# A change to a kernel

A Trainium2 kernel in raw Bass. Each change is traced through the code before it is run; then its result is given, and at the end why.

## The inputs

From the reference program:

~~~python
D_MODEL = 1024
BATCH = 1
SEQ = 1024
DEPTH = 1
DEC_BATCH = 8
DEC_SEQ = 4
PAST_LEN = 8192
PAGE_SIZE = 128
D_MIX = D_MODEL
D_POOL = D_MIX // 4
POOL_WINDOWS = (2, 4, 8, 16)
N_POOL_GROUPS = len(POOL_WINDOWS)
POOL_GW = D_POOL // N_POOL_GROUPS
POOL_BUF = max(POOL_WINDOWS) - 1
D_SSM = D_MIX - D_POOL
SSM_HEADDIM = 64
SSM_HEADS = D_SSM // SSM_HEADDIM
SSM_GROUPS = 2
SSM_HPG = SSM_HEADS // SSM_GROUPS
SSM_STATE = 128
CONV_W = 4
CONV_DIM = D_SSM + 2 * SSM_GROUPS * SSM_STATE
CHUNK = 128
D_IN = D_POOL + D_SSM + CONV_DIM + SSM_HEADS
N_MEM = 256
MEM_HEADS = 4
MEM_HD = D_MODEL // MEM_HEADS
D_FF = 2816
EPS = 1e-6
kernel_name = 'hybrid_pool_ssd_macaron_decode_step'
~~~

The reference program's inputs, by name, type and shape:

~~~text
x_prompt: float32 [1, 1024, 1024]
x_sample: float32 [8, 4, 1024]
mem_prompt: float32 [1, 256, 1024]
cache_mem_k: float32 [1, 8, 256, 4, 256]
cache_mem_v: float32 [1, 8, 256, 4, 256]
state_pool: float32 [1, 8, 15, 256]
state_conv: float32 [1, 8, 3, 1280]
state_ssm: float32 [1, 8, 12, 64, 128]
g_ffn1: float32 [1, 1024]
w1_gate: float32 [1, 1024, 2816]
w1_up: float32 [1, 1024, 2816]
w1_down: float32 [1, 2816, 1024]
g_mix: float32 [1, 1024]
w_in: float32 [1, 1024, 2316]
conv_w: float32 [1, 4, 1280]
conv_b: float32 [1, 1280]
dt_bias: float32 [1, 12]
a_log: float32 [1, 12]
d_skip: float32 [1, 12]
ssm_norm: float32 [1, 768]
w_pool: float32 [1, 4, 64, 64]
pool_scale: float32 [1, 256]
w_out: float32 [1, 1024, 1024]
g_mem: float32 [1, 1024]
w_mem_k: float32 [1, 1024, 1024]
w_mem_v: float32 [1, 1024, 1024]
g_xq: float32 [1, 1024]
w_xq: float32 [1, 1024, 1024]
w_xo: float32 [1, 1024, 1024]
g_ffn2: float32 [1, 1024]
w2_gate: float32 [1, 1024, 2816]
w2_up: float32 [1, 1024, 2816]
w2_down: float32 [1, 2816, 1024]
g_final: float32 [1024]
~~~

## The kernel

This version passes the check below. Parts that the changes do not touch are left out, as marked.

~~~python
from contextlib import ExitStack
import concourse.bass as bass
from concourse import mybir
F32 = mybir.dt.float32
F32R = mybir.dt.float32r
I32 = mybir.dt.int32
ALU = mybir.AluOpType
ACT = mybir.ActivationFunctionType
AX = mybir.AxisListType
P = 128
D = 1024
KT = D // P
SEQ = 1024
NB = 8
SL = 4
NS = NB * SL
T = SEQ + NS
TN = T // 3
NT = 3
LASTP = SEQ - 2 * TN
DFF = 2816
FT = DFF // P
CHUNKS = FT // 2
EPS = 1e-6
D_POOL, D_SSM, CONV_DIM, HEADS, HD, ST = 256, 768, 1280, 12, 64, 128
# ... lines 26 to 28 left out
YT = D_SSM // P
# ... lines 30 to 35 left out
G1, GMIX, GMEM, GXQ, GF2, GFIN, CW, CB, GSSM, PSC = 0, 8, 16, 24, 32, 40, 48, 88, 98, 104
NPAR = 106
U_K, U_V, U_F1, U_IN, U_OUT, U_XQ, U_XO, U_F2 = 0, 8, 16, 82, 100, 108, 116, 124
U_END = U_F2 + 3 * FT
# ... lines 40 to 45 stand in the diff
def cols(n):
    return slice(n * TN, (n + 1) * TN)
def bc(ap, shape):
    return ap.to_broadcast(shape)
def build(nc, A, O):
    ctx = ExitStack()
    with ctx:
# ... lines 53 to 63 left out
        def sb(name, reg, off, shape, dt=F32):
            return nc.alloc_sbuf_tensor_at(name, list(shape), dt, offset=at[reg] + off)
# ... lines 66 to 68 left out
        w_hi = sb("w_hi", "WH", 0, [P, 6, 1024], F32R)
        w_lo = sb("w_lo", "WL", 0, [P, 6, 1024], F32R)
        w_raw = sb("w_raw", "WR", 0, [P, 3, 1024])
        sq = sb("sq", "MID", 0, [P, KT, TN])
        hf = sb("hf", "MID", 11264, [P, KT, TN])
        mid_hi = sb("mid_hi", "MID", 22528, [P, 2, T], F32R)
        mid_lo = sb("mid_lo", "MID", 30976, [P, 2, T], F32R)
        gate = sb("gate", "MID", 39424, [P, 2, TN])
        prod = sb("prod", "MID", 42240, [P, 2, TN])
# ... lines 78 to 90 left out
        ones = const("ones", [P, P])
# ... lines 92 to 136 left out
            t = sb(name, "HH", ho[0], shape)
# ... lines 138 to 157 left out
            t = sb(name, "HL", so[0], shape, dt)
# ... lines 159 to 171 left out
        ser = [sb(f"ser{i}", "HH", 10240 + 448 * i, [P, NTT, HEADS]) for i in range(7)]
# ... lines 173 to 187 left out
        pm = [sb("pm0", "C", diag_at, [P, 2, P]), sb("pm1", "C", upper_at, [P, 2, P])]
# ... lines 189 to 195 stand in the diff
        def sem(name):
            return ctx.enter_context(nc.semaphore(name))
        w_dma = [sem(f"w_dma{i}") for i in range(3)]
        w_hid, w_ready, kv_used = sem("w_hid"), sem("w_ready"), sem("kv_used")
# ... lines 200 to 202 left out
        tr_ready, tr_act, tr_dve = sem("tr_ready"), sem("tr_act"), sem("tr_dve")
# ... lines 204 to 211 stand in the diff
        act_c = sem("act_c")
        pool_c = sem("pool_c")
        p_ready, p_free = sem("p_ready"), sem("p_free")
        s_spill = sem("s_spill")
        s_back = [sem(f"s_back{n}") for n in range(NT)]
# ... lines 217 to 244 left out
                                              sem("b_e"), sem("b_v"))
# ... lines 246 to 252 stand in the diff
        wv = {n: kview(n) for n in ("w1_gate", "w1_up", "w1_down", "w2_gate", "w2_up", "w2_down", "w_in", "w_out",
# ... lines 254 to 261 left out
        def norm_banks(v, n):
            return (bank[1], bank[1]) if v == 2 and n < 2 else (bank[6], bank[7])
        block = ctx.enter_context(nc.Block())
        def wait_used(eng, w, i):
# ... lines 266 to 281 left out
                f = 0 if w < U_IN - 6 else 1
# ... lines 283 to 289 stand in the diff
        def _(eng):
            def unit(w, ring, src):
                wait(eng, w_ready, w - 2)
                dst = w_raw[:, ring, :].rearrange("p (a b) -> p a b", a=src.shape[1])
                eng.dma_start(dst, src).then_inc(w_dma[ring], 16)
# ... lines 295 to 298 left out
            eng.dma_start(parrow[GFIN:GFIN + KT, :], A["g_final"].rearrange("(r c) -> r c", c=P)).then_inc(s_par, 16)
# ... lines 300 to 321 left out
            def ffn_units(u0, name, i):
                for j in range(6):
# ... lines 324 to 326 left out
                    if j < 4:
                        first = (2 * i + j // 2) * P
# ... lines 329 to 432 left out
            for n in range(NT):
                eng.dma_start(x[:, :, cols(n)], x_spill[:, :, cols(n)]).then_inc(s_back[n], 16)
            unit(U_XO + 7, (U_XO + 7) % 3, wv["w_xo"][:, :, 7 * P:8 * P])
            with eng.Fori(0, CHUNKS) as i:
                ffn_units(U_F2, "w2", i)
            yp = O["y_prompt"].rearrange("a (t p) d -> p (a t) d", p=P)
            for t in range(9):
# ... lines 440 to 451 stand in the diff
            eng.wait_ge(s_hout, 16)
# ... lines 453 to 455 left out
        def _(eng):
            def lo(w, slot, ring):
                eng.wait_ge(w_hid, w + 1)
                eng.tensor_tensor(w_lo[:, slot, :], w_raw[:, ring, :], w_hi[:, slot, :].bitcast(F32), ALU.subtract)\
                   .then_inc(w_ready, 1)
# ... lines 461 to 463 left out
            def norm_lo(v, n, src=None, k0=0, half=4, off=0):
                w = 3 * v + n
                eng.wait_ge(n_hi, 2 * w + 1)
                s = hf[:, 0:half, :] if src is None else src[:, 0:half, cols(n)]
                eng.tensor_tensor(h_lo[:, off:off + half, cols(n)], s,
                                  h_hi[:, off:off + half, cols(n)].bitcast(F32), ALU.subtract).then_inc(n_lop, 1)
            eng.memset(ones[:, :], 1.0).then_inc(s_const, 1)
# ... lines 471 to 476 left out
            eng.affine_select(out=below[:, :], in_=ones[:, :], compare_op=ALU.is_gt, fill=0.0, base=0,
                              pattern=[[-1, P]], channel_multiplier=1).then_inc(s_const, 1)
            for p in range(U_K // 2, U_F1 // 2 + 2):
                lo_pair(2 * p)
# ... lines 481 to 507 stand in the diff
            eng.iota(ramp_i[:, :], pattern=[[1, PBUF]], base=1, channel_multiplier=0).then_inc(s_wpz, 1)
            eng.wait_ge(s_wdtr, 1)
            eng.tensor_tensor(wdt_lo[:, :, :], wdt[:, :, :], wdt_hi[:, :, :].bitcast(F32), ALU.subtract)\
# ... lines 511 to 513 left out
            eng.wait_ge(z_ready, 6 * NT)
# ... lines 515 to 517 left out
            def link(ins):
                c[0] += 1
                ins.then_inc(pool_c, 1)
                eng.wait_ge(pool_c, c[0])
# ... lines 522 to 603 left out
            body = ffn_loop(U_F2, 1)
# ... lines 605 to 608 left out
        def _(eng):
            c = [0]
            def hi_unit(u0, j, i):
                w = u0 + j
                slot, ring = w % 6, w % 3
                if isinstance(i, int) and w + 6 * i >= U_END:
                    return
                wait_used(eng, w - 6, i)
                eng.wait_ge(w_dma[ring], 32 * i + 16 * (w // 3 + 1))
                eng.activation(w_hi[:, slot, :], w_raw[:, ring, :], ACT.Copy).then_inc(w_hid, 1)
            def hi_pair(w):
                hi_unit(w, 0, 0)
                hi_unit(w, 1, 0)
            def link(ins):
# ... lines 623 to 633 stand in the diff
                k = slice(H * half, H * half + H)
                s = hf[:, k, :] if src is None else src[:, k, cols(n)]
                eng.activation(h_hi[:, off + H * half:off + H * half + H, cols(n)], s, ACT.Copy).then_inc(n_hi, 1)
# ... lines 637 to 644 left out
            eng.activation(mem_hi[:, :, :], memf[:, :, :], ACT.Copy).then_inc(mem_a, 1)
# ... lines 646 to 672 left out
            norm_hi(0, 0, 1)
            norm_sq(0, 2, x)
            for n in (1, 2):
# ... lines 676 to 711 stand in the diff
            pj = 0
            for pair in range(9):
                hi_pair(U_IN + 4 + 2 * pair)
                if pair == 7:
                    eng.wait_ge(pmix, 2)
                    for i in range(2):
                        for n in range(NT):
                            eng.wait_ge(pmm, 3 * i + n + 1)
                            eng.activation(pool_out[:, i, cols(n)], bank[(6, 7)[(3 * i + n) % 2]][:, 0:TN],
                                           ACT.Copy, scale=par[:, PSC + i:PSC + i + 1]).then_inc(po_hi, 1)
                for n in range(NT):
                    if pair == 5:
                        eng.wait_ge(dt_raw, n + 1)
                        wait(eng, dt_ready, n - 1)
                        eng.activation(dtT[n % 2][0:HEADS, 0:DT_TILES[n][1]],
                                       bank[(4, 7, 6)[n]][0:HEADS, 0:DT_TILES[n][1]], ACT.Copy).then_inc(dt_copied, 1)
                    for mm in range(2):
                        m = 2 * pair + mm
                        src = bank[pj % 4]
                        eng.wait_ge(p_ready, pj + 1)
                        if pair < 5:
                            dst = pre[mm]
# ... lines 734 to 738 left out
                            ins = eng.activation(dst[:, a:a + w], src[:, 0:w], ACT.Copy)
                            if n == 2:
                                eng.activation(fresh[:, mm, 0:24].rearrange("p (b t) -> p b t", t=3),
                                               src[:, LASTP:TN].rearrange("p (b t) -> p b t", t=SL)[:, :, 1:], ACT.Copy)
                                ins = eng.activation(
# ... lines 744 to 885 left out
            for i in range(NHT):
# ... lines 887 to 899 left out
                if i == S_OUT:
                    eng.wait_ge(b_v, NB)
                    eng.activation(o_s[:, 0:512], bank[3][0:NS, :], ACT.Copy).then_inc(b_o, 1)
# ... lines 903 to 910 left out
            split_norm(4, F_X1 + 24 + 12, U_F2 + 2)
            for half in range(2):
                norm_hi(4, 2, half)
# ... lines 914 to 929 stand in the diff
            def link(ins):
                c[0] += 1
                ins.then_inc(dve_c, 1)
                eng.wait_ge(dve_c, c[0])
                return ins
# ... lines 935 to 944 stand in the diff
                ms, y, s = nrm[:, 0, 0:3], nrm[:, 1, 0:3], nrm[:, 2, 0:3]
                link(eng.tensor_scalar(ms, norm_banks(v, n)[0][:, 0:3], 1.0 / width, EPS, ALU.mult, ALU.add))
                newton(ms, y, s)
                wait(eng, n_bc, w)
                eng.tensor_tensor(diag[:, :].rearrange("p (a b) -> p a b", a=3),
                                  bc(ident[:, :].unsqueeze(1), [P, 3, P]), bc(y.unsqueeze(2), [P, 3, P]), ALU.mult)\
                   .then_inc(n_rs, 1)
            def norm_hf(v, n, k, g, src, dst=None, K=KT):
                w = 3 * v + n
                if k == 0:
                    eng.wait_ge(n_bc, w + 1)
                    if dst is None:
                        wait(eng, n_lop, w)
                        wait(eng, n_lod, w)
                out = hf[:, k, :] if dst is None else dst[:, k, cols(n)]
                ins = eng.scalar_tensor_tensor(out=out, in0=src[:, k, cols(n)], scalar=par[:, g + k:g + k + 1],
                                               in1=norm_banks(v, n)[1][:, P:P + TN], op0=ALU.mult, op1=ALU.mult)
                if k % (K // 2) == K // 2 - 1:
                    ins.then_inc(n_hf, 1)
            def norm_lo(v, n, src=None, H=4, off=0):
                w = 3 * v + n
                eng.wait_ge(n_hi, 2 * w + 2)
                s = hf[:, H:2 * H, :] if src is None else src[:, H:2 * H, cols(n)]
                o = slice(off + H, off + 2 * H)
                eng.tensor_tensor(h_lo[:, o, cols(n)], s, h_hi[:, o, cols(n)].bitcast(F32), ALU.subtract)\
                   .then_inc(n_lod, 1)
# ... lines 971 to 993 left out
            def kv_evac(dst, base_):
                eng.wait_ge(kv_used, 8 * (base_ + 1))
                for h in range(2):
                    eng.tensor_copy(dst[:, 1, 512 * h:512 * h + 512], bank[2 + h][:, :]).then_inc(kv_dve, 1)
# ... lines 998 to 1001 left out
            for g in range(4):
                t, h = divmod(g, 2)
# ... lines 1004 to 1029 stand in the diff
                xc = x[:, m, cols(n)]
# ... lines 1031 to 1071 stand in the diff
            eng.wait_ge(s_stT, 1)
            link(eng.tensor_copy(convT[:, :, :, :].rearrange("p m b t -> p (m b t)"), bank[5][:, 0:240]))
# ... lines 1074 to 1083 left out
            def conv(m):
# ... lines 1085 to 1092 left out
                for k in range(4):
# ... lines 1094 to 1098 left out
                    else:
                        eng.scalar_tensor_tensor(out=d[:, 0:SEQ], in0=pc[:, k:k + SEQ], scalar=wk, in1=d[:, 0:SEQ],
                                                 op0=ALU.mult, op1=ALU.add)
                        ins = eng.scalar_tensor_tensor(out=ds_, in0=ps[:, :, k:k + SL], scalar=wk, in1=ds_,
# ... lines 1103 to 1197 left out
            for q_ in range(STEPS):
# ... lines 1199 to 1206 left out
                for g in range(2):
                    eng.wait_ge(e_done, 3 * q_ + g if q_ else 1)
                    e3 = ew[0:M, g * HG * M:(g + 1) * HG * M].rearrange("p (h l) -> p h l", h=HG)
# ... lines 1210 to 1220 stand in the diff
                eng.wait_ge(yd_ready, q_ + 1)
# ... lines 1222 to 1248 left out
                for j in range(YT):
# ... lines 1250 to 1253 left out
                    ins = eng.scalar_tensor_tensor(out=xs[:, j, tok], in0=xs[:, j, tok], scalar=dskip[:, j:j + 1],
                                                   in1=ps, op0=ALU.mult, op1=ALU.add)
                link(ins)
                if q_ == 0:
# ... lines 1258 to 1271 left out
                    for j in range(YT):
                        eng.wait_ge(s_h0s, j + 1)
                        for half in range(2):
                            eng.wait_ge(s_h0st, 2 * j + half + 1)
                            hb = h0[:, 4 * half:4 * half + 4, j, :]
                            eng.tensor_tensor(hb, hb, bank[(2, 3, 5, 6)[2 * (j % 2) + half]][:, :]
                                              .rearrange("p (b n) -> p b n", b=4), ALU.add).then_inc(s_h0n, 1)
# ... lines 1279 to 1281 left out
            for k in range(YT):
                norm_hf(2, 1, k, GSSM, xs, dst=xs, K=YT)
            eng.wait_ge(po_hi, 7)
            eng.tensor_tensor(h_lo[:, 0:2, :], pool_out[:, :, :], h_hi[:, 0:2, :].bitcast(F32), ALU.subtract)\
# ... lines 1286 to 1291 stand in the diff
            norm_lo(2, 2, src=xs, H=3, off=2)
            def add_out(p0, back, v, g):
                def add(group, n, four):
                    for c_ in four:
# ... lines 1296 to 1300 left out
                        link(eng.tensor_tensor(xc, xc, bank[j % 4][:, 0:TN], ALU.add))
                        eng.sem_inc(p_free, 1)
                        eng.sem_inc(f_x, 1)
# ... lines 1304 to 1320 stand in the diff
                    norm_hf(v, 2, k, g, x)
                norm_lo(v, 2)
# ... lines 1323 to 1375 left out
            eng.tensor_tensor(h_lo[:, :, SEQ:T], bank[7][:, 0:256].rearrange("p (j t) -> p j t", j=KT),
                              h_hi[:, :, SEQ:T].bitcast(F32), ALU.subtract).then_inc(a_ol, 1)
# ... lines 1378 to 1398 stand in the diff
            def three(out, a_hi, a_lo, b_hi, b_lo, first, last):
# ... lines 1400 to 1414 stand in the diff
                eng.wait_ge(n_rs, w + 1)
                wait(eng, n_hf, 2 * w)
                eng.matmul(norm_banks(v, n)[1][:, P:P + TN], ones[:, :], diag[:, 0:TN], start=True, stop=True).then_inc(n_bc, 1)
            def norm_ready(v, n):
                eng.wait_ge(n_lop, 3 * v + n + 1)
                eng.wait_ge(n_lod, 3 * v + n + 1)
# ... lines 1421 to 1441 left out
            def mem_unit(w, k):
                eng.wait_ge(w_ready, w + 1)
                s = w % 6
                for t in range(2):
                    for h in range(2):
                        ms, wc = slice(t * P, (t + 1) * P), slice(512 * h, 512 * h + 512)
# ... lines 1448 to 1460 left out
            for k in range(KT):
# ... lines 1462 to 1470 left out
                if k == 5:
                    eng.wait_ge(kt_copied, 4)
                    norm_stat(0, 0)
                if k == 6:
                    norm_bc(0, 0)
# ... lines 1476 to 1534 stand in the diff
                s = w % 6
                out = bank[pj[0] % 4][:, 0:TN]
# ... lines 1537 to 1559 left out
            for pair in range(9):
                w = U_IN + 2 * pair
                eng.wait_ge(w_ready, w + 2)
                if pair == 5:
                    eng.wait_ge(s_wdtr, 2)
                    for c_, (a, w_) in enumerate(DT_TILES):
                        for k in range(KT):
                            mm = three(bank[(4, 7, 6)[c_]][0:HEADS, 0:w_], wdt_hi[:, k, :], wdt_lo[:, k, :],
                                       h_hi[:, k, a:a + w_], h_lo[:, k, a:a + w_], k == 0, k == KT - 1)
                        mm.then_inc(dt_raw, 1)
# ... lines 1570 to 1581 stand in the diff
                        for t in range(a // P, (a + w_ + P - 1) // P):
# ... lines 1583 to 1635 left out
            def turn_x(q_):
# ... lines 1637 to 1645 left out
                for j in range(8):
                    src = xs[:, j, tok] if j < 6 else bcT[:, j - 6, tok]
# ... lines 1648 to 1674 left out
            for q_ in range(STEPS):
                ch, M, tok = chunk(q_)
                eng.wait_ge(e_done, 3 * q_ + 1)
                if q_ > 1:
                    for g in range(2):
                        mm = eng.matmul(bank[(7, 4)[g]][:, 0:384], bcT[:, 2 + g, tok], hT[:, 384 * g:384 * g + 384],
# ... lines 1681 to 1691 stand in the diff
                    if h % HG == 0:
# ... lines 1693 to 1746 left out
                for j in range(YT):
                    for half in range(2):
                        bk = bank[(2, 3, 5, 6)[2 * (j % 2) + half]]
                        wait(eng, s_h0n, 2 * j + half - 3)
                        eng.matmul(bk[:, :], xde[0:NS, 2 * j:2 * j + 2, :].rearrange("p a b -> p (a b)"),
                                   bx[:, j // 3, 4 * half:4 * half + 4, :].rearrange("p a b -> p (a b)"), start=True,
# ... lines 1753 to 1759 stand in the diff
                    for n in range(NT):
                        for second in range(2):
                            w = u0 + 4 * group + 2 * second
                            if n == 0:
                                eng.wait_ge(w_ready, w + 2)
# ... lines 1765 to 1768 left out
                            step = (norm_stat, norm_bc)[second]
# ... lines 1770 to 1835 left out
            for i in range(NHT):
# ... lines 1837 to 1854 left out
                if i == S_TURN:
                    eng.wait_ge(b_o, 2)
                    for j in range(KT):
                        mm = eng.transpose(bank[7][:, NS * j:NS * j + NS], o_s[:, j * P:(j + 1) * P], ident[0:NS, 0:NS])
# ... lines 1859 to 1885 stand in the diff
        'ssm_norm', 'w_pool', 'pool_scale', 'w_out', 'g_mem', 'w_mem_k', 'w_mem_v', 'g_xq', 'w_xq', 'w_xo',
        'g_ffn2', 'w2_gate', 'w2_up', 'w2_down', 'g_final']
_OUTS = [('y_prompt', (1, SEQ, D)), ('y_sample', (NB, SL, D)), ('mem_k_prompt', (1, 1, NMEM, MH, MHD)),
# ... lines 1889 to 1892 left out
def kernel(**inputs):
# ... lines 1894 to 1898 left out
    arrays, ins, outs = {}, {}, {}
    for name in _INS:
        a = _np.ascontiguousarray(inputs[name])
        arrays[f"in_{name}_dram"] = a
        ins[name] = nc.dram_tensor(f"in_{name}_dram", a.shape, _mybir.dt.from_np(a.dtype), kind="ExternalInput").ap()
    for name, shape in _OUTS:
        outs[name] = nc.dram_tensor(f"out_{name}_dram", shape, _mybir.dt.float32, kind="ExternalOutput").ap()
# ... lines 1906 to 1908 left out
~~~

## The check

Each version is built for the chip and then run in the instruction-level simulator with its race detector on. The run must end, and the outputs must be finite and agree with the reference within bounds. A version can fail by a data race, a semaphore race, a deadlock, NaN or inf, wrong values, a read of memory that it has not written, or a refusal by the build. The simulator fills memory that was never written with NaN and refuses most reads of bytes that still belong to an earlier tile.

## Change 1, to the kernel above

~~~diff
--- before.py
+++ after.py
@@ -40,6 +40,7 @@
 IN_BLOCKS = list(range(8, 18)) + [0, 1] + list(range(2, 8))
 DT_TILES = ((0, 3 * P), (3 * P, 3 * P), (6 * P, T - 6 * P))
 NORM_SUBS = ((0, 128), (128, 128), (256, 96))
+TURNS = ((0, 0), (1, 0), (0, 1), (1, 1), (0, 2), (1, 2))
 def wait(eng, sem, value):
     if not (isinstance(value, int) and value <= 0):
         eng.wait_ge(sem, value)
@@ -189,7 +190,7 @@
         p_s = sb("p_s", "MID", 1024, [P, NMEM])
         pT_s = sb("pT_s", "MID", 2048, [P, 2, P])
         o_s = sb("o_s", "MID", 3072, [NS, D])
-        yrow = sb("yrow", "MID", 22528, [P, 2, D])
+        yrow = [sb(f"yrow{t}", "HH" if t < 8 else "HL", 4096 * (t % 8), [P, D]) for t in range(9)]
         bank = [ctx.enter_context(nc.psum_tensor(f"bank{i}", [P, 512], F32)) for i in range(8)]
         x_spill = nc.dram_tensor("x_spill", [P, KT, T], F32).ap()
         kT_spill = nc.dram_tensor("kT_spill", [P, KT, NMEM], F32).ap()
@@ -204,8 +205,9 @@
         kv_act, kv_dve, kt_ready, kt_copied = (sem("kv_act"), sem("kv_dve"),
                                                          sem("kt_ready"), sem("kt_copied"))
         s_kvout, s_ktout = sem("s_kvout"), sem("s_ktout")
-        n_sq, n_st, n_rs, n_bc, n_hf, n_hi, n_lop, n_lod = (sem("n_sq"), sem("n_st"), sem("n_rs"), sem("n_bc"),
-                                                            sem("n_hf"), sem("n_hi"), sem("n_lop"), sem("n_lod"))
+        n_sq, n_sum, n_st, n_rs, n_bc, n_hf, n_hi, n_lop, n_lod = (
+            sem("n_sq"), sem("n_sum"), sem("n_st"), sem("n_rs"), sem("n_bc"), sem("n_hf"), sem("n_hi"), sem("n_lop"),
+            sem("n_lod"))
         f_g, f_u, f_s, f_p, f_mh, f_ml, f_d, f_x = (sem("f_g"), sem("f_u"), sem("f_s"), sem("f_p"),
                                                     sem("f_mh"), sem("f_ml"), sem("f_d"), sem("f_x"))
         dve_c = sem("dve_c")
@@ -246,7 +248,7 @@
         b_q, b_p, b_o = sem("b_q"), sem("b_p"), sem("b_o")
         y_t = sem("y_t")
         y_c = [sem("y_c0"), sem("y_c1")]
-        s_y = [sem("s_y0"), sem("s_y1")]
+        s_y = sem("s_y")
         s_dd = sem("s_dd")
         def kview(name):
             return A[name].rearrange("l (k p) m -> p (l k) m", p=P)
@@ -283,7 +285,7 @@
             u0 = (U_F1, U_F2)[f]
             stage, it = (w - u0) // 2 % 3, (w - u0) // 6
             if stage < 2:
-                eng.wait_ge(f_u, 66 * f + 6 * it + 3 * (stage + 1) + 6 * i)
+                eng.wait_ge(f_u, 66 * f + 6 * it + 5 + stage + 6 * i)
             else:
                 eng.wait_ge(f_d, 264 * f + 24 * (it + 1) + 24 * i)
         @block.sync
@@ -440,12 +442,10 @@
                 for h in range(2):
                     eng.wait_ge(y_c[h], t + 1)
                 if t < 8:
-                    eng.dma_start(yp[:, t, :], yrow[:, t % 2, :]).then_inc(s_y[t % 2], 16)
+                    eng.dma_start(yp[:, t, :], yrow[t][:, :]).then_inc(s_y, 16)
                 else:
-                    eng.dma_start(O["y_sample"].rearrange("b s d -> (b s) d"), yrow[0:NS, t % 2, :])\
-                       .then_inc(s_y[t % 2], 16)
-            eng.wait_ge(s_y[0], 16 * 5)
-            eng.wait_ge(s_y[1], 16 * 4)
+                    eng.dma_start(O["y_sample"].rearrange("b s d -> (b s) d"), yrow[t][0:NS, :]).then_inc(s_y, 16)
+            eng.wait_ge(s_y, 16 * 9)
             eng.wait_ge(s_kvout, 32)
             eng.wait_ge(s_dd, 16)
             eng.wait_ge(s_h0o, 16 * YT)
@@ -481,27 +481,29 @@
             for n in range(NT):
                 norm_lo(0, n)
             def ffn_loop(u0, f):
-                def body(i):
-                    for stage in range(3):
-                        p0 = u0 + 4 + 2 * stage
-                        for d in range(2):
-                            w = p0 + d + 6 * i
-                            if not (isinstance(w, int) and w >= U_END):
-                                lo(w, (p0 + d) % 6, (p0 + d) % 3)
-                        if stage < 2:
-                            for n in range(NT):
-                                gi = 66 * f + 3 * stage + n + 6 * i
-                                eng.wait_ge(f_mh, gi + 1)
-                                eng.tensor_tensor(mid_lo[:, stage, cols(n)], prod[:, (3 * stage + n) % 2, :],
-                                                  mid_hi[:, stage, cols(n)].bitcast(F32), ALU.subtract)\
-                                   .then_inc(f_ml, 1)
+                def weights(j, i):
+                    for u in (u0 + j, u0 + j + 1):
+                        w = u + 6 * i
+                        if not (isinstance(w, int) and w >= U_END):
+                            lo(w, u % 6, u % 3)
+                def body(i, v=None):
+                    weights(4, i)
+                    for t, (stage, n) in enumerate(TURNS):
+                        gi = 66 * f + t + 6 * i
+                        eng.wait_ge(f_mh, gi + 1)
+                        eng.tensor_tensor(mid_lo[:, stage, cols(n)], prod[:, t % 2, :],
+                                          mid_hi[:, stage, cols(n)].bitcast(F32), ALU.subtract).then_inc(f_ml, 1)
+                        if t >= 4:
+                            if v is not None:
+                                norm_lo(v, t - 4)
+                            weights(2 * t - 2, i)
                 return body
             body = ffn_loop(U_F1, 0)
             body(0)
-            with eng.Fori(1, CHUNKS) as i:
+            with eng.Fori(1, CHUNKS - 1) as i:
                 body(i)
-            for n in range(NT):
-                norm_lo(1, n)
+            body(CHUNKS - 1, v=1)
+            norm_lo(1, 2)
             eng.wait_ge(s_spill, 48)
             eng.wait_ge(n_hf, 12)
             eng.memset(wpool[:, :, :], 0.0).then_inc(s_wpz, 1)
@@ -623,11 +625,14 @@
                 c[0] += 1
                 ins.then_inc(act_c, 1)
                 eng.wait_ge(act_c, c[0])
-            def norm_sq(v, n, src, K=KT, dst=None):
+            def norm_sq(v, n, src, K=KT, dst=None, half=None):
                 w = 3 * v + n
                 wait(eng, n_st, w)
-                out = sq[:, 0:K, :] if dst is None else dst[:, 0:K, cols(n)]
-                eng.activation(out, src[:, 0:K, cols(n)], ACT.Square).then_inc(n_sq, 1)
+                k = slice(0, K) if half is None else slice(4 * half, 4 * half + 4)
+                out = sq[:, k, :] if dst is None else dst[:, k, cols(n)]
+                ins = eng.activation(out, src[:, k, cols(n)], ACT.Square)
+                if half != 0:
+                    ins.then_inc(n_sq, 1)
             def norm_hi(v, n, half, src=None, H=4, off=0):
                 w = 3 * v + n
                 eng.wait_ge(n_hf, 2 * w + half + 1)
@@ -676,36 +681,62 @@
                 norm_hi(0, n, 0)
                 norm_hi(0, n, 1)
             eng.wait_ge(s_kvout, 32)
+            def ffn_turn(f, i, t):
+                stage, n = TURNS[t]
+                gi = 66 * f + t + 6 * i
+                eng.wait_ge(f_g, gi + 1)
+                wait(eng, f_p, gi - 1)
+                eng.activation(gate[:, t % 2, :], bank[t % 2][:, 0:TN], ACT.Silu).then_inc(f_s, 1)
+                eng.wait_ge(f_p, gi + 1)
+                wait(eng, f_d, 264 * f + 24 * i - 24 + 8 * (n + 1))
+                eng.activation(mid_hi[:, stage, cols(n)], prod[:, t % 2, :], ACT.Copy).then_inc(f_mh, 1)
             def ffn(u0, f, i):
-                for stage in range(2):
-                    hi_unit(u0, 4 + 2 * stage, i)
-                    hi_unit(u0, 5 + 2 * stage, i)
-                    for n in range(NT):
-                        gl = 3 * stage + n
-                        gi = 66 * f + gl + 6 * i
-                        eng.wait_ge(f_g, gi + 1)
-                        wait(eng, f_p, gi - 1)
-                        eng.activation(gate[:, gl % 2, :], bank[gl % 2][:, 0:TN], ACT.Silu).then_inc(f_s, 1)
-                        eng.wait_ge(f_p, gi + 1)
-                        wait(eng, f_d, 264 * f + 24 * i - 24 + 8 * (n + 1))
-                        eng.activation(mid_hi[:, stage, cols(n)], prod[:, gl % 2, :], ACT.Copy).then_inc(f_mh, 1)
+                hi_unit(u0, 4, i)
+                hi_unit(u0, 5, i)
+                for t in range(6):
+                    ffn_turn(f, i, t)
+                    if t >= 4:
+                        hi_unit(u0, 2 * t - 2, i)
+                        hi_unit(u0, 2 * t - 1, i)
+            def ffn_last(u0, f, v, base_, normed=None):
+                i = CHUNKS - 1
+                def hi_half(n, half):
+                    if normed is None:
+                        norm_hi(v, n, half)
+                hi_unit(u0, 4, i)
+                hi_unit(u0, 5, i)
+                for t in range(4):
+                    ffn_turn(f, i, t)
+                for n in range(2):
+                    eng.wait_ge(f_x, base_ - 24 + 8 * (n + 1))
+                    norm_sq(v, n, x)
+                ffn_turn(f, i, 4)
+                hi_half(0, 0)
+                hi_half(0, 1)
+                hi_unit(u0, 6, i)
+                hi_unit(u0, 7, i)
+                ffn_turn(f, i, 5)
+                hi_half(1, 0)
+                hi_half(1, 1)
                 hi_unit(u0, 8, i)
                 hi_unit(u0, 9, i)
+                if normed is not None:
+                    normed(0)
+                    normed(1)
+                for half in range(2):
+                    eng.wait_ge(f_x, base_ - 4 + 4 * half)
+                    norm_sq(v, 2, x, half=half)
+                hi_half(2, 0)
+                hi_half(2, 1)
+                if normed is not None:
+                    for t in (2, 3, 4):
+                        normed(t)
             F_X1 = 24 * CHUNKS
             F_X2 = 2 * 24 * CHUNKS + 48
             ffn(U_F1, 0, 0)
-            with eng.Fori(1, CHUNKS) as i:
+            with eng.Fori(1, CHUNKS - 1) as i:
                 ffn(U_F1, 0, i)
-            for n in range(2):
-                eng.wait_ge(f_x, F_X1 - 24 + 8 * (n + 1))
-                norm_sq(1, n, x)
-            norm_hi(1, 0, 0)
-            norm_hi(1, 0, 1)
-            eng.wait_ge(f_x, F_X1)
-            norm_sq(1, 2, x)
-            for n in (1, 2):
-                norm_hi(1, n, 0)
-                norm_hi(1, n, 1)
+            ffn_last(U_F1, 0, 1, F_X1)
             eng.wait_ge(s_wdt, 16 * 4)
             eng.activation(wdt_hi[:, :, :], wdt[:, :, :], ACT.Copy).then_inc(s_wdtr, 1)
             eng.wait_ge(s_spill, 48)
@@ -914,16 +945,13 @@
             ffn(U_F2, 1, 0)
             with eng.Fori(1, CHUNKS - 1) as i:
                 ffn(U_F2, 1, i)
-            ffn(U_F2, 1, CHUNKS - 1)
-            for n in range(NT):
-                eng.wait_ge(f_x, F_X2 - 24 + 8 * (n + 1))
-                norm_sq(5, n, x)
-            for t in range(9):
+            def y_out(t):
                 M = P if t < 8 else NS
                 eng.wait_ge(y_t, 2 * t + 1)
-                if t >= 2:
-                    eng.wait_ge(s_y[t % 2], 16 * (t // 2))
-                eng.activation(yrow[0:M, t % 2, 0:512], bank[2 * (t % 2)][0:M, :], ACT.Copy).then_inc(y_c[0], 1)
+                eng.activation(yrow[t][0:M, 0:512], bank[2 * (t % 2)][0:M, :], ACT.Copy).then_inc(y_c[0], 1)
+            ffn_last(U_F2, 1, 5, F_X2, normed=y_out)
+            for t in range(5, 9):
+                y_out(t)
         @block.vector
         def _(eng):
             c = [0]
@@ -935,10 +963,22 @@
             def newton(ms, y, s):
                 link(eng.tensor_scalar(y.bitcast(I32), ms.bitcast(I32), 1, None, ALU.logical_shift_right))
                 link(eng.tensor_scalar(y.bitcast(I32), y.bitcast(I32), -1.0, float(0x5F3759DF), ALU.mult, ALU.add))
-                for step in range(4):
+                for step in range(3):
                     link(eng.tensor_tensor(s, y, y, ALU.mult))
                     link(eng.scalar_tensor_tensor(out=s, in0=s, scalar=-0.5, in1=ms, op0=ALU.mult, op1=ALU.mult))
                     link(eng.scalar_tensor_tensor(out=y, in0=s, scalar=1.5, in1=y, op0=ALU.add, op1=ALU.mult))
+            def norm_sum(v, n):
+                w = 3 * v + n
+                eng.wait_ge(n_sq, w + 1)
+                if v == 2:
+                    a = z[:, :, cols(n)]
+                    link(eng.tensor_tensor(a[:, 0:3, :], a[:, 0:3, :], a[:, 3:6, :], ALU.add))
+                    link(eng.tensor_tensor(a[:, 0, :], a[:, 0, :], a[:, 1, :], ALU.add))
+                    eng.tensor_tensor(a[:, 0, :], a[:, 0, :], a[:, 2, :], ALU.add).then_inc(n_sum, 1)
+                else:
+                    link(eng.tensor_tensor(sq[:, 0:4, :], sq[:, 0:4, :], sq[:, 4:8, :], ALU.add))
+                    link(eng.tensor_tensor(sq[:, 0:2, :], sq[:, 0:2, :], sq[:, 2:4, :], ALU.add))
+                    eng.tensor_tensor(sq[:, 0, :], sq[:, 0, :], sq[:, 1, :], ALU.add).then_inc(n_sum, 1)
             def norm_rs(v, n, width):
                 w = 3 * v + n
                 eng.wait_ge(n_st, w + 1)
@@ -1004,26 +1044,25 @@
                 eng.wait_ge(kt_ready, g + 1)
                 eng.tensor_copy(kT0[:, 4 * h:4 * h + 4, t * P:(t + 1) * P],
                                 bank[6][:, :].rearrange("p (k m) -> p k m", k=4)).then_inc(kt_copied, 1)
+            norm_sum(0, 0)
             norm_rs(0, 0, D)
             for k in range(KT):
                 norm_hf(0, 0, k, G1, x)
             kv_evac(vtok, 1)
             norm_lo(0, 0)
             for n in (1, 2):
+                norm_sum(0, n)
                 norm_rs(0, n, D)
                 for k in range(KT):
                     norm_hf(0, n, k, G1, x)
                 norm_lo(0, n)
-            def ffn_products(f, i):
-                for stage in range(2):
-                    for n in range(NT):
-                        gl = 3 * stage + n
-                        gi = 66 * f + gl + 6 * i
-                        eng.wait_ge(f_s, gi + 1)
-                        eng.wait_ge(f_u, gi + 1)
-                        wait(eng, f_ml, gi - 1)
-                        eng.tensor_tensor(prod[:, gl % 2, :], gate[:, gl % 2, :], bank[2 + gl % 2][:, 0:TN], ALU.mult)\
-                           .then_inc(f_p, 1)
+            def ffn_product(f, i, t):
+                gi = 66 * f + t + 6 * i
+                eng.wait_ge(f_s, gi + 1)
+                eng.wait_ge(f_u, gi + 1)
+                wait(eng, f_ml, gi - 1)
+                eng.tensor_tensor(prod[:, t % 2, :], gate[:, t % 2, :], bank[2 + t % 2][:, 0:TN], ALU.mult)\
+                   .then_inc(f_p, 1)
             def ffn_add(f, i, n, m):
                 dl = 8 * n + m
                 eng.wait_ge(f_d, 264 * f + dl + 24 * i + 1)
@@ -1031,41 +1070,64 @@
                 eng.scalar_tensor_tensor(out=xc, in0=bank[4 + dl % 2][:, 0:TN], scalar=0.5, in1=xc, op0=ALU.mult,
                                          op1=ALU.add).then_inc(f_x, 1)
             def ffn(f, i):
-                ffn_products(f, i)
-                for n in range(NT):
+                for t in range(4):
+                    ffn_product(f, i, t)
+                for m in range(KT):
+                    ffn_add(f, i, 0, m)
+                for t in (4, 5):
+                    ffn_product(f, i, t)
+                for n in (1, 2):
                     for m in range(KT):
                         ffn_add(f, i, n, m)
-            def ffn_last(f, v, g, width, dst=None):
+            def ffn_last(f, v, g, width, dst=None, early=None):
                 i = CHUNKS - 1
-                ffn_products(f, i)
+                for t in range(4):
+                    ffn_product(f, i, t)
                 for m in range(KT):
                     ffn_add(f, i, 0, m)
                 for m in range(4):
                     ffn_add(f, i, 1, m)
-                norm_rs(v, 0, width)
+                norm_sum(v, 0)
                 for m in range(4, 8):
                     ffn_add(f, i, 1, m)
-                eng.wait_ge(f_x, FX[f] - 16)
-                for m in range(4):
+                norm_rs(v, 0, width)
+                norm_sum(v, 1)
+                for k in range(4):
+                    norm_hf(v, 0, k, g, x, dst)
+                ffn_product(f, i, 4)
+                for k in range(4, KT):
+                    norm_hf(v, 0, k, g, x, dst)
+                norm_rs(v, 1, width)
+                if dst is None:
+                    norm_lo(v, 0)
+                for k in range(4):
+                    norm_hf(v, 1, k, g, x, dst)
+                ffn_product(f, i, 5)
+                for k in range(4, KT):
+                    norm_hf(v, 1, k, g, x, dst)
+                if early is not None:
+                    early(0)
+                    early(1)
+                for m in range(KT):
                     ffn_add(f, i, 2, m)
-                    norm_hf(v, 0, m, g, x, dst)
-                norm_rs(v, 1, width)
-                for m in range(4, 8):
-                    ffn_add(f, i, 2, m)
-                    norm_hf(v, 0, m, g, x, dst)
-            FX = (24 * CHUNKS, 2 * 24 * CHUNKS + 48)
+                if dst is None:
+                    norm_lo(v, 1)
+                if early is not None:
+                    early(2)
+                norm_sum(v, 2)
+                if early is not None:
+                    early(3)
+                norm_rs(v, 2, width)
+                if early is not None:
+                    early(4)
+                for k in range(KT):
+                    norm_hf(v, 2, k, g, x, dst)
+                if dst is None:
+                    norm_lo(v, 2)
             ffn(0, 0)
             with eng.Fori(1, CHUNKS - 1) as i:
                 ffn(0, i)
             ffn_last(0, 1, GMIX, D)
-            norm_lo(1, 0)
-            for k in range(KT):
-                norm_hf(1, 1, k, GMIX, x)
-            norm_rs(1, 2, D)
-            norm_lo(1, 1)
-            for k in range(KT):
-                norm_hf(1, 2, k, GMIX, x)
-            norm_lo(1, 2)
             eng.wait_ge(s_spill, 48)
             for i in range(2):
                 link(eng.memset(pre[i][:, 0:3], 0.0))
@@ -1210,11 +1272,13 @@
                     eng.tensor_tensor(e3, e3, bc(sm[0:M, g * M:(g + 1) * M].unsqueeze(1), [M, HG, M]), ALU.mult)\
                        .then_inc(wg_ready, 1)
                 if q_ == Y_STAT0:
+                    norm_sum(2, 0)
                     norm_rs(2, 0, D_SSM)
                 if q_ == Y_BC0:
                     for k in range(YT):
                         norm_hf(2, 0, k, GSSM, xs, dst=xs, K=YT)
                 if q_ == Y_STAT1:
+                    norm_sum(2, 1)
                     norm_rs(2, 1, D_SSM)
                 if 0 < q_ < STEPS - 1:
                     make_ud(q_ + 1)
@@ -1286,6 +1350,7 @@
                .then_inc(po_lo, 1)
             norm_lo(2, 0, src=xs, H=3, off=2)
             norm_lo(2, 1, src=xs, H=3, off=2)
+            norm_sum(2, 2)
             norm_rs(2, 2, D_SSM)
             for k in range(YT):
                 norm_hf(2, 2, k, GSSM, xs, dst=xs, K=YT)
@@ -1304,17 +1369,20 @@
                 for n in range(NT):
                     add(0, n, range(4))
                 add(1, 0, range(4))
+                norm_sum(v, 0)
                 add(1, 1, (0, 1))
                 norm_rs(v, 0, D)
                 add(1, 1, (2, 3))
                 for k in range(KT):
                     norm_hf(v, 0, k, g, x)
+                norm_sum(v, 1)
+                norm_lo(v, 0)
                 add(1, 2, (0, 1))
                 norm_rs(v, 1, D)
                 add(1, 2, (2, 3))
-                norm_lo(v, 0)
                 for k in range(KT):
                     norm_hf(v, 1, k, g, x)
+                norm_sum(v, 2)
                 norm_lo(v, 1)
                 norm_rs(v, 2, D)
                 for k in range(KT):
@@ -1378,21 +1446,12 @@
             add_out(102, 1, 4, GF2)
             with eng.Fori(0, CHUNKS - 1) as i:
                 ffn(1, i)
-            ffn_last(1, 5, GFIN, D, dst=x)
-            for k in range(KT):
-                norm_hf(5, 1, k, GFIN, x, dst=x)
             def y_out(t):
                 M = P if t < 8 else NS
                 eng.wait_ge(y_t, 2 * t + 2)
-                if t >= 2:
-                    eng.wait_ge(s_y[t % 2], 16 * (t // 2))
-                eng.tensor_copy(yrow[0:M, t % 2, 512:1024], bank[2 * (t % 2) + 1][0:M, :]).then_inc(y_c[1], 1)
-            y_out(0)
-            norm_rs(5, 2, D)
-            y_out(1)
-            for k in range(KT):
-                norm_hf(5, 2, k, GFIN, x, dst=x)
-            for t in range(2, 9):
+                eng.tensor_copy(yrow[t][0:M, 512:1024], bank[2 * (t % 2) + 1][0:M, :]).then_inc(y_c[1], 1)
+            ffn_last(1, 5, GFIN, D, dst=x, early=y_out)
+            for t in range(5, 9):
                 y_out(t)
         @block.tensor
         def _(eng):
@@ -1400,15 +1459,13 @@
                 eng.matmul(out, a_hi, b_hi, start=first, stop=False)
                 eng.matmul(out, a_hi, b_lo, start=False, stop=False)
                 return eng.matmul(out, a_lo, b_hi, start=False, stop=last)
-            def norm_stat(v, n, K=KT):
+            def norm_stat(v, n):
                 w = 3 * v + n
-                eng.wait_ge(n_sq, w + 1)
+                eng.wait_ge(n_sum, w + 1)
                 wait(eng, n_rs, w)
                 for j, (o, m) in enumerate(NORM_SUBS):
-                    for k in range(K):
-                        s_ = sq[:, k, o:o + m] if v != 2 else z[:, k, n * TN + o:n * TN + o + m]
-                        mm = eng.matmul(norm_banks(v, n)[0][0:m, j:j + 1], s_, ones[:, 0:1], start=(k == 0),
-                                        stop=(k == K - 1))
+                    s_ = sq[:, 0, o:o + m] if v != 2 else z[:, 0, n * TN + o:n * TN + o + m]
+                    mm = eng.matmul(norm_banks(v, n)[0][0:m, j:j + 1], s_, ones[:, 0:1], start=True, stop=True)
                 mm.then_inc(n_st, 1)
             def norm_bc(v, n):
                 w = 3 * v + n
@@ -1476,59 +1533,93 @@
             norm_stat(0, 1)
             eng.wait_ge(kv_act, 4)
             eng.wait_ge(kv_dve, 4)
-            def ffn_half(u0, f, i, stage, n, what):
-                gl = 3 * stage + n
-                gi = 66 * f + gl + 6 * i
+            def ffn_half(u0, f, i, t, what):
+                stage, n = TURNS[t]
+                gi = 66 * f + t + 6 * i
                 slot = (u0 + 2 * stage + what) % 6
                 wait(eng, (f_s, f_p)[what], gi - 1)
-                out = bank[2 * what + gl % 2][:, 0:TN]
+                out = bank[2 * what + t % 2][:, 0:TN]
                 for k in range(KT):
                     ks = slice(k * P, (k + 1) * P)
                     mm = three(out, w_hi[:, slot, ks], w_lo[:, slot, ks], h_hi[:, k, cols(n)], h_lo[:, k, cols(n)],
                                k == 0, k == KT - 1)
                 mm.then_inc((f_g, f_u)[what], 1)
-                return mm
-            def ffn_down(u0, f, i, n, m):
-                dl = 8 * n + m
-                wait(eng, f_x, FXB[f] + dl + 24 * i - 1)
-                out = bank[4 + dl % 2][:, 0:TN]
-                ms = slice(m * P, (m + 1) * P)
-                for fi in range(2):
-                    slot = (u0 + 4 + fi) % 6
-                    mm = three(out, w_hi[:, slot, ms], w_lo[:, slot, ms], mid_hi[:, fi, cols(n)],
-                               mid_lo[:, fi, cols(n)], fi == 0, fi == 1)
-                mm.then_inc(f_d, 1)
-                return mm
+            def ffn_turn(u0, f, i, t):
+                ffn_half(u0, f, i, t, 0)
+                ffn_half(u0, f, i, t, 1)
+            def ffn_down(u0, f, i, n):
+                eng.wait_ge(f_ml, 66 * f + 2 * (n + 1) + 6 * i)
+                for m in range(KT):
+                    dl = 8 * n + m
+                    wait(eng, f_x, FXB[f] + dl + 24 * i - 1)
+                    out = bank[4 + dl % 2][:, 0:TN]
+                    ms = slice(m * P, (m + 1) * P)
+                    for fi in range(2):
+                        slot = (u0 + 4 + fi) % 6
+                        mm = three(out, w_hi[:, slot, ms], w_lo[:, slot, ms], mid_hi[:, fi, cols(n)],
+                                   mid_lo[:, fi, cols(n)], fi == 0, fi == 1)
+                    mm.then_inc(f_d, 1)
             FXB = (0, 24 * CHUNKS + 48)
-            def ffn(u0, f, i, first=None, steps=((), ()), last=None):
-                for stage in range(2):
-                    eng.wait_ge(w_ready, u0 + 2 * stage + 2 + 6 * i)
-                    for n in range(NT):
-                        if first is not None and stage == 0:
-                            norm_ready(first, n)
-                        for what in range(2):
-                            ffn_half(u0, f, i, stage, n, what)
-                            if stage == 0 and n == 0:
-                                for step, v, tile in steps[what]:
-                                    step(v, tile)
+            def ffn(u0, f, i):
+                eng.wait_ge(w_ready, u0 + 2 + 6 * i)
+                ffn_turn(u0, f, i, 0)
+                eng.wait_ge(w_ready, u0 + 4 + 6 * i)
+                for t in (1, 2, 3):
+                    ffn_turn(u0, f, i, t)
                 eng.wait_ge(w_ready, u0 + 6 + 6 * i)
-                for n in range(NT):
-                    eng.wait_ge(f_ml, 66 * f + 3 + n + 1 + 6 * i)
-                    for m in range(KT):
-                        ffn_down(u0, f, i, n, m)
-                        if last is not None and m == 3:
-                            if n == 1:
-                                norm_stat(last, 0)
-                            if n == 2:
-                                norm_stat(last, 1)
-                    if last is not None and n == 1:
-                        norm_bc(last, 0)
-                    if last is not None and n == 2:
-                        norm_bc(last, 1)
-            ffn(U_F1, 0, 0, first=0, steps=(((norm_bc, 0, 1),), ((norm_stat, 0, 2), (norm_bc, 0, 2))))
+                ffn_down(u0, f, i, 0)
+                for t in (4, 5):
+                    ffn_turn(u0, f, i, t)
+                ffn_down(u0, f, i, 1)
+                ffn_down(u0, f, i, 2)
+            def ffn_first(u0, f, v):
+                norm_ready(v, 0)
+                eng.wait_ge(w_ready, u0 + 2)
+                ffn_half(u0, f, 0, 0, 0)
+                if v == 0:
+                    norm_bc(v, 1)
+                ffn_half(u0, f, 0, 0, 1)
+                norm_stat(v, 2)
+                eng.wait_ge(w_ready, u0 + 4)
+                ffn_half(u0, f, 0, 1, 0)
+                norm_bc(v, 2)
+                ffn_half(u0, f, 0, 1, 1)
+                norm_ready(v, 1)
+                for t in (2, 3):
+                    ffn_turn(u0, f, 0, t)
+                eng.wait_ge(w_ready, u0 + 6)
+                ffn_down(u0, f, 0, 0)
+                norm_ready(v, 2)
+                for t in (4, 5):
+                    ffn_turn(u0, f, 0, t)
+                ffn_down(u0, f, 0, 1)
+                ffn_down(u0, f, 0, 2)
+            def ffn_last(u0, f, v, early=None):
+                i = CHUNKS - 1
+                eng.wait_ge(w_ready, u0 + 2 + 6 * i)
+                ffn_turn(u0, f, i, 0)
+                eng.wait_ge(w_ready, u0 + 4 + 6 * i)
+                for t in (1, 2, 3):
+                    ffn_turn(u0, f, i, t)
+                eng.wait_ge(w_ready, u0 + 6 + 6 * i)
+                ffn_down(u0, f, i, 0)
+                ffn_down(u0, f, i, 1)
+                norm_stat(v, 0)
+                ffn_half(u0, f, i, 4, 0)
+                norm_bc(v, 0)
+                ffn_half(u0, f, i, 4, 1)
+                norm_stat(v, 1)
+                ffn_half(u0, f, i, 5, 0)
+                norm_bc(v, 1)
+                ffn_half(u0, f, i, 5, 1)
+                if early is not None:
+                    early(0)
+                    early(1)
+                ffn_down(u0, f, i, 2)
+            ffn_first(U_F1, 0, 0)
             with eng.Fori(1, CHUNKS - 1) as i:
                 ffn(U_F1, 0, i)
-            ffn(U_F1, 0, CHUNKS - 1, last=1)
+            ffn_last(U_F1, 0, 1)
             pj = [0]
             def project(w, n):
                 wait(eng, p_free, pj[0] - 3)
@@ -1570,12 +1661,10 @@
                 for n in range(NT):
                     if pair == 0:
                         norm_ready(1, n)
-                    if pair == 0 and n == 0:
-                        norm_stat(1, 2)
                     for mm in range(2):
                         project(w + mm, n)
-                        if pair == 0 and n == 0 and mm == 0:
-                            norm_bc(1, 2)
+                        if pair == 0 and n == 0:
+                            (norm_stat, norm_bc)[mm](1, 2)
                     if pair == 5:
                         eng.wait_ge(dt_copied, n + 1)
                         a, w_ = DT_TILES[n]
@@ -1681,11 +1770,11 @@
                                         start=True, stop=True)
                     mm.then_inc(yo_ready, 1)
                 if q_ == Y_STAT0:
-                    norm_stat(2, 0, K=YT)
+                    norm_stat(2, 0)
                 if q_ == Y_BC0:
                     norm_bc(2, 0)
                 if q_ == Y_STAT1:
-                    norm_stat(2, 1, K=YT)
+                    norm_stat(2, 1)
                 eng.wait_ge(xd_ready, 2 * q_ + 1)
                 wait(eng, y_ev, q_)
                 for h in range(HEADS):
@@ -1753,7 +1842,7 @@
                                    stop=True).then_inc(s_h0st, 1)
                 turn_x(1)
                 segments(1)
-            norm_stat(2, 2, K=YT)
+            norm_stat(2, 2)
             eng.wait_ge(po_lo, 1)
             def project_all(u0, first=None, last=None):
                 for group in range(2):
@@ -1859,27 +1948,27 @@
                     mm.then_inc(b_r, 1)
             eng.wait_ge(a_ol, 33)
             project_all(U_XO, last=4)
-            ffn(U_F2, 1, 0, first=4, steps=(((norm_stat, 4, 2),), ((norm_bc, 4, 2),)))
+            ffn_first(U_F2, 1, 4)
             with eng.Fori(1, CHUNKS - 1) as i:
                 ffn(U_F2, 1, i)
-            ffn(U_F2, 1, CHUNKS - 1, last=5)
             def y_turn(t):
                 M = P if t < 8 else NS
-                eng.wait_ge(n_hf, 2 * (15 + min(2, (t * P + M - 1) // TN) + 1))
                 if t == 0:
                     eng.wait_ge(f_s, 132)
                     eng.wait_ge(f_p, 132)
                 for h in range(2):
+                    eng.wait_ge(n_hf, 2 * (15 + min(2, (t * P + M - 1) // TN)) + h + 1)
                     wait(eng, y_c[h], t - 1)
                     for k in range(4):
                         mm = eng.transpose(bank[2 * (t % 2) + h][0:M, k * P:(k + 1) * P],
                                            x[:, 4 * h + k, t * P:t * P + M], ident[:, :])
                     mm.then_inc(y_t, 1)
-            y_turn(0)
+            ffn_last(U_F2, 1, 5, early=y_turn)
+            for t in (2, 3, 4):
+                y_turn(t)
             norm_stat(5, 2)
-            y_turn(1)
             norm_bc(5, 2)
-            for t in range(2, 9):
+            for t in range(5, 9):
                 y_turn(t)
 _INS = ['x_prompt', 'x_sample', 'mem_prompt', 'cache_mem_k', 'cache_mem_v', 'state_pool', 'state_conv', 'state_ssm',
         'g_ffn1', 'w1_gate', 'w1_up', 'w1_down', 'g_mix', 'w_in', 'conv_w', 'conv_b', 'dt_bias', 'a_log', 'd_skip',
~~~

### Trace

1. Hunks in order.
- `TURNS` gives the order (stage, n).
- `yrow` becomes nine [P, D] tiles: 0–7 in HH, 8 in HL.
- `n_sum` is added, and `s_y` becomes one semaphore.
- `wait_used` changes its `f_u` count.
- Sync stores use `yrow[t]`.
- Pool `body` follows TURNS and peels the last chunk with `norm_lo(v, ...)`.
- ACT gets a half-wise `norm_sq`, `ffn_turn`, `ffn_last` and a callback `normed`.
- DVE gets three Newton steps, `norm_sum`, split products and a new `ffn_last`.
- PE `norm_stat` contracts plane 0 only and waits on `n_sum`. `ffn_first`, `ffn_last` and `y_turn` move norm steps and output turns.

2. Weight reuse. TURNS puts stage 0 at t = 0, 2, 4 and stage 1 at t = 1, 3, 5. The last reader of stage 0 is t=4, the fifth `f_u`, and of stage 1 the sixth. `6 * it + 5 + stage + 6 * i` gives 5 and 6. In chunk 0, unit 22 replaces unit 16 after `f_u` 5. Sync needs `w_ready` 20 for it, met before the loop. Unit 24 needs 22, which Pool's `weights(4, i)` supplies. In chunk 10, the same code forms units 82 to 85. The first branches of `wait_used` are left out, so how they treat an integer i of 10 for F1 is unseen; the F2 calls already used that form.

3. Middle trip, i=5, f=0. PE runs turns 0–3, then `ffn_down(0)` waits `f_ml` 32, which is t=0 and t=1. Both have n=0, so both halves of `mid` for tile 0 are there. Tiles 1 and 2 wait 34 and 36, also right. ACT overwrites `mid_hi[:, stage, cols(n)]` after `f_d >= 24*5-24+8(n+1)`, the previous chunk's tile n. Prod slot t%2 is rewritten after `f_ml >= gi-1`, which is t-2. Banks t%2 and 2+t%2 are guarded by `f_s`/`f_p >= gi-1`. DVE does products 0–3, eight adds, then products 4 and 5, matching PE.

4. First chunk. Does `norm_stat(0, 2)` in `ffn_first` starve? It needs `n_sum` 3. DVE reaches `norm_sum(0, 2)` after `norm_lo(0, 1)`, which needs `n_hi` 4, hence `n_hf` 4 and `n_bc` 2. PE issues `norm_bc(0, 1)` one half-turn earlier. ACT's `norm_sq(0, 2)` needs `n_st` 2, given by `norm_stat(0, 1)`. Then `norm_bc(0, 2)` needs `n_rs` 3 and `n_hf` 4. Turn 2 reads tile 1 after `norm_ready(v, 1)`, turn 4 reads tile 2 after `norm_ready(v, 2)`. For tile 0, `norm_stat(0, 0)` sits behind `kt_copied` 4 and DVE's sum comes right after those copies.

5. Last chunk of F1, f_x base 264. ACT after turn 3 waits 248 and squares tile 0. DVE adds tile 0 and half of tile 1, then `norm_sum(1, 0)` needs only that square. It goes on to the remaining adds, which let PE finish down(1) and reach `norm_stat(1, 0)`. ACT's second square waits 256 and `n_st` 4, both now met. PE runs half (4,0), then `norm_bc(1, 0)` on `n_rs` 4. DVE's `norm_hf(1, 0)` k=0..3 follows, then product 4 (half (4,1) is issued without needing it). ACT turn 4 completes, and casts the halves at `n_hf` 7 and 8.

6. Could that cast overwrite `h_hi` tile 0 under PE? Its readers are turns 0 and 1; ACT has passed `f_p` 65, which implies `f_u` 65. Tile 1's readers are turns 2 and 3, behind `f_p` 66. Tile 2's cast follows `f_x` 264, hence down(2), which PE issues after turn 5. The Trainium skill's TensorE page says matmuls complete in program order, so that closes tile 2.

7. Does tile 1's `norm_hf` find `hf` free? It waits `n_lop` 4 and `n_lod` 4. Pool runs `norm_lo(v, 0)` at t=4 before `weights(6, i)`, and ACT casts before `hi_unit(u0, 6, i)`, the same order. PE's `norm_bc(1, 1)` follows half (5,0), which needs only `f_s` 64, and `n_hf` 8. Product 5 then releases ACT turn 5. No cycle. Tile 2's square waits 260 and 264; only the second half increments `n_sq`, on ACT's strict FIFO.

8. `norm_sum` arithmetic: 8 to 4 to 2 to 1 planes, or for v=2 six to three, then planes 1 and 2 added onto 0. Every dependent pair has `link`. ACT cannot rewrite `sq` before `n_st`, which follows `n_sum`. Stat banks are rewritten after `n_rs`, whose bank read is linked. Three Newton steps from about 3.4% error reach fp32 roundoff.

9. Norm 2. At Y_STAT0, DVE's sum stands exactly where it already waited on `n_st`. The final `norm_stat(2, 2)` now waits for a sum placed after `norm_hf(2, 1)` and `norm_lo(2, 1)`. Is `norm_bc(2, 1)` before it? The very next PE line waits `po_lo`, which DVE signals after `norm_hf(2, 1)`; so it must be earlier. The sum's other inputs come from ACT, whose lines there are left out.

10. `add_out`: `norm_sum(v, 1)` precedes `add(1, 2, (0, 1))`. It needs ACT's square, which can follow the tile-1 adds. `split_norm` is left out; a weight wait there on tile-2 adds before that square would form a cycle, but nothing printed shows one.

11. Output tail. HH tiles end at 8·4096 = 32768, `h_hi` holds 8·1056·4 = 33792. ACT writes `yrow[0]` after `y_t` 1; PE issues that turn after half (5,1), the last `h_hi`/`h_lo` read. Banks 0–3 are covered by `f_s`/`f_p` 132. Turn t=2 spans columns 256–383 and waits `n_hf` 33 and 34, covering both tiles; t=4 ends at 639, below 704; t=5 waits 35.

12. Cycle test: PE turns 0 and 1, down(2), then turns 2 and 3 need `y_c` 1 and 2, given before or independently. Turn 4 needs `y_c` 3: ACT `normed(2)` after its squares and DVE `early(2)`. `norm_stat(5, 2)` then frees `norm_rs` before `early(4)`. Turn 5 needs `y_c` 4 and `n_hf` 35, all reachable. The sync wait is for all 144 of `s_y`, so no partial count is relied on.

13. Weighing: no printed line leads to a fault. The riskiest new access is `yrow` over `h_hi` during the last chunk, closed by `eng.wait_ge(y_t, 2 * t + 1)` behind PE's in-order turn. Remaining doubt sits in the unseen `split_norm` and `wait_used` branches. The forecast is a pass.

Verdict before the run: it passes the check (chance of passing: 80 in 100).

### Result

The version failed with a data race.

~~~text
PsumBankConflict: PSUM bank conflict (core 0): PE WRITE(bank0) and the earlier DVE READ(bank0) both use PSUM bank 0, partitions 0-31, and nothing orders them: the earlier instruction is DVE instruction #1249 and engine PE is only synchronized with DVE instructions through #1248.
Prior Instruction I-4985 : DVE TensorTensor wait:S[p_ready]>=125 out=[dt.float32@x_49_set+7040:[[8448, 128], [1, 352]]] in=[dt.float32@x_49_set+7040:[[8448, 128], [1, 352]], dt.float32@bank0_set:[[512, 128], [1, 352]]] op=AluOpType.add  update:S[dve_c]++1
Current Instruction I-12048 :  PE Matmult wait:S[f_s]>=65 out=[dt.float32@bank0_set:[[512, 128], [1, 352]]] in=[dt.float32r@h_hi_50_set:[[8448, 128], [1, 352]], dt.float32r@w_hi_52_set+4096:[[6144, 128], [1, 128]]] start_tensor_calc=True stop_tensor_calc=False tile_size=(128, 128) tile_position=(0, 0) 
~~~

## Trying a fix

PE's first half-turn of the second FFN writes bank0 (`f_s` 66-1 = 65) while DVE's `add_out` may still read it: `p_ready` 125 is j = 124, and 124 % 4 = 0. That add is in `add(1, 2, (2, 3))`. The old `norm_lo(v, 0)` followed it, so `norm_ready(4, 0)` also ordered the adds. Change 1 moved `norm_lo(v, 0)` before `add(1, 2, (0, 1))`, and the `f_s` count of 65 dates from the first FFN. Projections still have `p_free`; `ffn_first` has nothing. PE must wait for all adds, j = 125 in bank 1 and 122, 123 in banks 2, 3 included. `f_x` reaches 264+48 = 312 = `FXB[1]` there; `FXB[0]` is 0. A wait in `ffn_first` keeps the earlier `norm_lo` and covers every turn.

~~~diff
--- before.py
+++ after.py
@@ -1574,4 +1574,5 @@
                 ffn_down(u0, f, i, 2)
             def ffn_first(u0, f, v):
+                wait(eng, f_x, FXB[f])
                 norm_ready(v, 0)
                 eng.wait_ge(w_ready, u0 + 2)
~~~

The count of 312 follows the last linked add, so banks 0 to 3 are free before any turn of the second FFN. Those adds need their projections and `norm_rs(4, 1)`, whose statistics PE likely issues in `project_all`, so no cycle appears. Later `f_x` increments come after this wait. The remaining risk is a second fault: `norm_bc(4, 2)` now stands behind `w_ready` of U_F2+4, and the Pool and ACT lines there are left out. Chance of passing: 82 in 100.

The patched version passed the check.

The run confirms that one wait in `ffn_first` closes the race; the patched version was not run on a chip. The patch cures the fault and keeps the earlier `norm_lo`. "PE must wait for all adds, j = 125 in bank 1" is false: turn 1 is the first to write bank 1, and `norm_stat(v, 2)` before it already waits for `norm_sum(v, 2)`, issued after the linked adds. Adds 122 and 123, in banks 2 and 3, stand before add 124 in DVE's order, and the message has PE synchronized with DVE up to the instruction before add 124. So "`ffn_first` has nothing" is false too; only add 124 in bank 0 was open. The count of 311 would do for it; 312 also orders turn 0 after add 125.

## Why change 1 failed

The deciding rule is in the message and on the Trainium skill's PSUM page: two engines on one bank and quadrant need an order. Before the change, the `n_lod` increment of `norm_lo(v, 0)`, issued behind every linked add, gave it. A chip could raise `PSUM_COLLISION` or overwrite the projection before x receives it; not run.

The trace in hindsight. Step 13 is false where it says "no printed line leads to a fault": the printed move of `norm_lo(v, 0)` does.

Step 3 holds for the trip it names, i=5, f=0. Its sentence "Banks t%2 and 2+t%2 are guarded by `f_s`/`f_p >= gi-1`" was never checked on a first trip. The guard is not enough at f=1, i=0, t=0, where the previous reader of the bank belongs to another phase.

Step 4 walked `ffn_first` only for f=0. Step 10 saw `add_out` reordered but asked only about cycles, never what `norm_ready(v, 0)` had protected. In the passing kernel `n_lod` 13 covered all 24 adds of the last projection.

The printed hunk shows that move. The wait `p_free` at `pj[0] - 3` reaches only 122 for the last projection, so it leaves add 124 open. The patched version passed, so no second fault showed behind this one.

To carry over. When an instruction that signals another engine is moved earlier past reads or writes of memory that the other engine reuses, list every PSUM bank or buffer whose reuse that signal had covered, and see whether another wait still covers it. Then check the first trip of each phase, where the loop's own counts may already be met by an earlier phase.
